# A change to a kernel

A Trainium2 kernel in raw Bass. Each change is traced through the code before it is run; then its result is given, and at the end why.

## The inputs

From the reference program:

~~~python
D_MODEL = 1024
BATCH = 1
SEQ = 512
DEPTH = 1
DEC_BATCH = 1
DEC_SEQ = 64
PAST_LEN = 512
CHUNK = 64
N_META = 16
HEAD_DIM = 64
A_HEADS = 4
B_HEADS = 8
A_WIDTH = A_HEADS * 2 * HEAD_DIM
B_WIDTH = B_HEADS * HEAD_DIM
MIX_WIDTH = A_WIDTH + B_WIDTH
QKV_WIDTH = 3 * MIX_WIDTH
ROT_DIM = HEAD_DIM // 4
ROPE_THETA = 500000.0
Q_BLOCK = 128
N_KEYS = 128
N_EXPERTS = N_KEYS * N_KEYS
PEER_HEADS = 8
PEER_TOPK = 16
D_KEY = 256
TOKEN_BLOCK = 256
EPS = 1e-6
NEG_BIG = -1e30
kernel_name = 'hybrid_diffattn_stickbreak_peer_stream'
_drawn_inputs = setup_inputs
def setup_inputs(seed: int = 0) -> dict:
    key = jax.random.key(seed)
    ks = jax.random.split(key, 19)
    nrm = lambda k, shape, scale=1.0: jax.random.normal(k, shape, jnp.float32) * scale
    t_cache = N_META + PAST_LEN
    return {
        'x_prompt': nrm(ks[0], (BATCH, SEQ, D_MODEL)),
        'x_sample': nrm(ks[1], (DEC_BATCH, DEC_SEQ, D_MODEL)),
        'cache_a_k': nrm(ks[2], (DEPTH, DEC_BATCH, t_cache, A_HEADS, 2 * HEAD_DIM)),
        'cache_a_v': nrm(ks[3], (DEPTH, DEC_BATCH, t_cache, A_HEADS, 2 * HEAD_DIM)),
        'cache_b_k': nrm(ks[4], (DEPTH, DEC_BATCH, t_cache, B_HEADS, HEAD_DIM)),
        'cache_b_v': nrm(ks[5], (DEPTH, DEC_BATCH, t_cache, B_HEADS, HEAD_DIM)),
        'meta_tokens': nrm(ks[6], (N_META, D_MODEL)),
        'g_attn': 1.0 + nrm(ks[7], (DEPTH, D_MODEL), 0.02),
        'w_qkv': nrm(ks[8], (DEPTH, D_MODEL, QKV_WIDTH), D_MODEL ** -0.5),
        'diff_lambda': nrm(ks[9], (DEPTH, 4, HEAD_DIM), 0.1),
        'a_norm_g': 1.0 + nrm(ks[10], (DEPTH, 2 * HEAD_DIM), 0.02),
        'b_norm_g': 1.0 + nrm(ks[11], (DEPTH, HEAD_DIM), 0.02),
        'w_o': nrm(ks[12], (DEPTH, MIX_WIDTH, D_MODEL), MIX_WIDTH ** -0.5),
        'g_ffn': 1.0 + nrm(ks[13], (DEPTH, D_MODEL), 0.02),
        'w_peer_q': nrm(ks[14], (DEPTH, D_MODEL, PEER_HEADS * D_KEY), D_MODEL ** -0.5),
        'peer_sub_keys': nrm(ks[15], (DEPTH, 2, N_KEYS, D_KEY // 2), (D_KEY // 2) ** -0.5),
        'peer_u': nrm(ks[16], (DEPTH, N_EXPERTS, D_MODEL), D_MODEL ** -0.5),
        'peer_v': nrm(ks[17], (DEPTH, N_EXPERTS, D_MODEL), PEER_HEADS ** -0.5),
        'g_final': 1.0 + nrm(ks[18], (D_MODEL,), 0.02),
    }
def setup_inputs(seed=0):
    import zlib
    import numpy as np
    out = dict(_drawn_inputs(seed))
    spreads = {}
    factors = {'diff_lambda': 3.393,
     'a_norm_g': 3.286,
     'b_norm_g': 3.03,
     'g_ffn': 8.462,
     'g_final': 8.307}
    for name, (base, spread) in spreads.items():
        noise = np.random.default_rng([zlib.crc32(name.encode()), seed]).standard_normal(out[name].shape)
        drawn = base * np.exp(spread * noise) if base else spread * noise
        out[name] = __import__('jax').numpy.asarray(drawn.astype(out[name].dtype))
    for name, factor in factors.items():
        out[name] = (out[name] * factor).astype(out[name].dtype)
    return out
~~~

## The kernel

This version passes the check below. Parts that the changes do not touch are left out, as marked.

~~~python
from contextlib import ExitStack
import numpy as np
import concourse.bass as bass
from concourse import mybir
F32 = mybir.dt.float32
F32R = mybir.dt.float32r
U32 = mybir.dt.uint32
ALU = mybir.AluOpType
ACT = mybir.ActivationFunctionType
AX_X = mybir.AxisListType.X
P = 128
D = 1024
KC = D // P
N_META, SEQ, DEC, PAST = 16, 512, 64, 512
HD = 64
AH, BH = 4, 8
KP = N_META + SEQ
T = KP + DEC
TQ = SEQ + DEC
HQ = TQ // 2
HT = T // 2
# ... lines 22 to 24 left out
SCALE = HD ** -0.5
NEG = -1e30
LOWEST = -3.0e38
N_QKV, N_WO, N_PQ = 24, 8, 16
B_WO = N_QKV
B_PQ = B_WO + N_WO
# ... lines 31 to 39 stand in the diff
NG_A, NG_B = 128, 64
HEADS, TOPK = 8, 16
PAIRS = HEADS * TOPK
# ... lines 43 to 89 left out
STORED = N_EXP - KEPT
V_TILES = [*range(N_EXP - KEPT // 2, N_EXP), *range(STORED, N_EXP - KEPT // 2), *range(STORED)]
C_ID, C_TRI, C_ONE, C_SEL, C_TWO, C_MASK, C_NEG, C_IOTA = (P * n for n in range(8))
C_IOTA16 = 8 * P
C_EPS = C_IOTA16 + TOPK
C_W = C_EPS + 1
N_HEADS = AH + BH
# ... lines 97 to 100 left out
Q_FROM = [0, 112, 240, 368, 496]
# ... lines 102 to 112 left out
N_BP = N_BU // 2
B_LAG = 2
PROBS = 4
# ... lines 116 to 121 stand in the diff
A_MAPS = [4, 2, 2, 1]
def a_maps(s):
    return s // 4 * sum(A_MAPS) + sum(A_MAPS[:s % 4])
def mean_tile(c):
    return A_AT + 4 * c + 5
# ... lines 127 to 132 left out
def bass_hybrid_step(nc, x_t, consts, tables, gains, lam_p, cache_k, cache_v, cache_vt, w_tiles, sub_keys,
# ... lines 134 to 137 left out
    with ExitStack() as ctx:
        base = [16512]
        def at(name, shape, dt, off):
            return nc.alloc_sbuf_tensor_at(name, shape, dt, offset=off)
# ... lines 142 to 147 left out
        def sem(name):
            return ctx.enter_context(nc.semaphore(name))
        xh_off = base[0]
# ... lines 151 to 157 left out
        stat = fixed("stat", [P, 16])
# ... lines 159 to 164 left out
        m0_hi = fixed("m0_hi", [P, KC, T], F32R)
        m0_lo = fixed("m0_lo", [P, KC, T], F32R)
        region = base[0]
        assert region <= 229344 - 121472
        off = region
        qkv = at("qkv", [P, 24, T], F32, off)
# ... lines 171 to 177 stand in the diff
        norm_off = off
        off += 4 * 4096
        k_cache = at("k_cache", [P, 8, T], F32, off)
# ... lines 181 to 187 stand in the diff
        nrs = at("nrs", [P, T], F32, norm_off + 2 * T * 4)
        ntmp = at("ntmp", [P, 2, T], F32, norm_off + 4 * T * 4)
        sq_sum = at("sq_sum", [P, T], F32, norm_off + 3 * T * 4)
        n1_off = region + 24 * T * 4
        nsq1 = at("nsq1", [P, 2, T], F32, n1_off)
        sq_sum1 = at("sq_sum1", [P, T], F32, n1_off + 2 * T * 4)
        nrs1 = at("nrs1", [P, 8], F32, n1_off + 3 * T * 4)
        off = m0_off
# ... lines 196 to 199 left out
                off += LOG_BUFS[u] * 2 * U_COLS[u] * 4
        assert off <= region
        wt_a = at("wt_a", [P, 5, P], F32, xh_off)
# ... lines 203 to 208 stand in the diff
        md_lo = at("md_lo", [P, KC, ND], F32R, region + KC * ND * 4)
        ring_off = [region + 2 * KC * ND * 4 + 4096 * k for k in range(3)] + [m0_off + 4096 * k for k in range(4)]
        ring = [at(f"ring{k}", [P, D], F32, ring_off[k]) for k in range(RING_V)]
        raw_u = [raw[:, 0], raw[:, 1]] + [at(f"raw{k}", [P, KC, P], F32, m0_off + 8192 + 4096 * (k - 2))[:] for k in (2, 3)]
        mq_hi = at("mq_hi", [P, KC, TQ], F32R, m0_off)
        mq_lo = at("mq_lo", [P, KC, TQ], F32R, m0_off + KC * TQ * 4)
# ... lines 215 to 230 left out
        off = norm_off + 6 * T * 4
# ... lines 232 to 277 left out
        ss = at("ss", [P, 16], F32, xh_off + 16384)
        ps = ctx.enter_context(nc.psum_tensor("ps", [P, 8, 512], F32))
# ... lines 280 to 282 left out
        ones, sel = cst[:, C_ONE:C_ONE + P], cst[:, C_SEL:C_SEL + N_HEADS * KC]
        two = cst[:, C_TWO:C_TWO + HD]
        negm, iota = cst[:, C_NEG:C_NEG + P], cst[:, C_IOTA:C_IOTA + P]
        iota16, eps = cst[:, C_IOTA16:C_IOTA16 + TOPK], cst[:, C_EPS:C_EPS + 1]
# ... lines 287 to 293 stand in the diff
        half_done = sem("half_done")
        free_qkv, free_wo, free_pq = sem("free_qkv"), sem("free_wo"), sem("free_pq")
        norm_sems = {n: {k: sem(f"{n}_{k}") for k in ("sq", "added", "sum", "std", "rs", "x", "hi", "lo") if k != no}
                     for n, no in (("n1", "x"), ("n2", "rs"))}
# ... lines 298 to 301 left out
        rope_step, rope_done = sem("rope_step"), sem("rope_done")
        lam_in_s = sem("lam_in_s")
        samples_copied = sem("samples_copied")
# ... lines 305 to 311 left out
        ak_stored, bkv_stored = sem("ak_stored"), sem("bkv_stored")
        av_stored = [sem(f"av_stored{h}") for h in range(AH)]
# ... lines 314 to 338 left out
        MULT, ADD, SUB = ALU.mult, ALU.add, ALU.subtract
# ... lines 340 to 369 left out
        def _(sp):
# ... lines 371 to 375 left out
            def load_tile(n):
                sp.wait_ge(w_split, n + 1)
                w = QKV_TILES[n] if n < N_QKV else n
# ... lines 379 to 382 left out
                    load_tile(0)
            def move_out(p):
                w = QKV_TILES[p]
# ... lines 386 to 398 stand in the diff
                    sp.dma_start(kv_out[w // 4 - 2][:, w % 4, :], qkv[:, w, :]).then_inc(bkv_stored, 16)
            for n in range(1, N_QKV + 2):
                load_tile(n)
# ... lines 402 to 498 left out
            for n, (b, m) in enumerate(FIN):
# ... lines 500 to 503 left out
        def _(pool):
            pool.wait_ge(x_in[KC - 1], 16)
            pool.dma_start(lam_in[:], lam_p.partition_broadcast(P)).then_inc(lam_in_s, 16)
            pool.dma_start(tab[:], tables).then_inc(tables_in, 16)
# ... lines 508 to 532 stand in the diff
                    nc.gpsimd.tensor_copy(k_cache[:, 4 + c, KP:T], qkv[:, w, KP:T]).then_inc(samples_copied, 1)
            pool.wait_ge(bkv_stored, 16 * 8)
            pool.wait_ge(ak_stored, 16 * 4)
            pool.wait_ge(half_done, 4 + 2 * B_PQ)
            pool.dma_start(subk[:], sub_keys).then_inc(subk_in, 16)
            pool.wait_ge(norm_sems["n2"]["lo"], KC)
            pool.dma_start(g_bc[:], g_rows[0, :].partition_broadcast(P)).then_inc(bc_in, 16)
            for s, (table, blk, k) in enumerate(OPS):
# ... lines 541 to 553 left out
        def _(pe):
            pe.sem_inc(half_done, 4)
            def tile(n, slot, bank, hi, lo, col, width, ready, chunk=None, beside=None):
                pe.wait_ge(w_split, n + 3)
                for h in range(2):
                    ready(h)
                    c0 = col + h * width
                    m = 0
                    for kc in range(KC):
                        if chunk is not None and h == 0:
                            chunk(kc)
                        for w, x in ((w_hi, hi), (w_hi, lo), (w_lo, hi)):
                            mm = nc.tensor.matmul(ps[:, bank + h, 0:width], w[:, slot, kc, :],
                                                  x[:, kc, c0:c0 + width], start=(m == 0), stop=(m == 23))
                            m += 1
                            if m == 24:
                                mm.then_inc(half_done, 1)
                            if beside is not None:
                                beside(24 * h + m - 1)
            def spread(name, bank, w, r, factor):
                for b in range(5):
                    m = min(P, w - P * b)
                    o = 512 * bank + P * b
                    mm = nc.tensor.matmul(psf[:, o:o + m], factor(b, m), ident[0:m, 0:m], start=True, stop=True)
# ... lines 578 to 588 stand in the diff
                w = (8 if c < 4 else 16) + c
                pe.wait_ge(free_qkv, evicted(w))
                if c or tail:
                    pe.wait_ge(vt_taken, 2 * c + tail)
                if n > A_AT:
                    pe.wait_ge(nm_ln, 2 * len([j for j in range(AH) if mean_tile(j) < n + tail]))
                    pe.wait_ge(a_prob, a_maps(min(NA, n - A_AT)))
                if not tail:
                    for kt in range(4):
                        mm = nc.tensor.transpose(ps[:, 5, kt * P:(kt + 1) * P], qkv[:, w, kt * P:(kt + 1) * P], ident)
                else:
                    pe.wait_ge(caches_in, 48)
                    pe.wait_ge(samples_copied, samples_upto(w))
                    nc.tensor.transpose(ps[0:80, 5, 0:P], qkv[:, w, 512:T], ident)
                    mm = nc.tensor.transpose(ps[0:80, 5, P:2 * P], vs_t[:, c, :], ident)
                mm.then_inc(vt_done, 1)
            def a_scores(s):
                h, kind = s // 4, s % 4
                if s == 0:
# ... lines 608 to 614 stand in the diff
                    pe.wait_ge(nm_ln, 2 * h)
                if kind == 3:
                    pe.wait_ge(caches_in, 48)
                    pe.wait_ge(samples_copied, samples_upto(4 + h))
                for i, o, w in A_SUB[kind]:
                    for b0 in range(0, w, 512):
                        n = min(512, w - b0)
                        for m in range(2):
                            r = slice(HD * m, HD * m + HD)
                            if kind < 3:
                                dst = ps[:, 2 + 2 * m + b0 // 512, o:o + n]
                                q, k = qkv[r, h, N_META + P * i:N_META + P * (i + 1)], qkv[r, 4 + h, b0:b0 + n]
                            else:
                                dst = ps[r, 2 + b0 // 512, 0:n]
# ... lines 629 to 632 left out
            def a_turn(s):
                kind, main = s % 4, A_MAIN[s % 4]
                pe.wait_ge(a_w, s + 1)
                if s:
                    pe.wait_ge(a_wt, s)
                    pe.wait_ge(a_out, s)
                    pe.wait_ge(nm_ln, 2 * len([c for c in range(AH) if mean_tile(c) <= A_AT + s]))
# ... lines 640 to 746 left out
            def b_values(first):
# ... lines 748 to 755 left out
                for g, (kind, kt, o, n) in enumerate(GROUPS[u]):
                    rows = K_ROWS[kt]
                    for idx in pair:
                        h = b_at(idx)[0]
                        r, vc = 64 * (h % 2), 512 + 64 * h
                        if kind == "s":
                            v = vb_cache[:, kt, 64 * h:64 * h + 64] if kt < 4 else v_nat[0:80, 5, vc:vc + 64]
                            dst, start = ps[r:r + 64, 7, 0:64], kt == 0
                        else:
                            v = v_nat[0:rows, kt, vc:vc + 64]
                            dst, start = ps[r:r + 64, 6, Q_FROM[kt]:512], kt == 4
                        mm = nc.tensor.matmul(dst, v, prob[0:rows, idx % PROBS, o:o + n], start=start, stop=True,
                                              skip_group_check=True)
                        if g == len(GROUPS[u]) - 1:
# ... lines 770 to 780 stand in the diff
                        a_scores(n - A_AT)
                    if i in (16, 42) and n in V_COLS:
                        turn_values(n, V_COLS[n], i // 42)
                    if i == 28 and 0 <= n - A_AT - 1 < NA:
                        a_values(n - A_AT - 1)
                    for c in range(AH):
                        if i == 22 and n == mean_tile(c):
                            pe.wait_ge(vt_taken, 2 * len([m for m in V_COLS if m <= n]) - (n in V_COLS))
                            pe.wait_ge(a_wt, min(NA, 4 * c + 5))
                            means(c, 5, 6)
                    if i == 30 and n == N_QKV - 2:
                        pe.wait_ge(b_consts, 1)
                        pe.wait_ge(caches_in, 48)
                        pe.wait_ge(samples_copied, samples_upto(16))
                        pe.wait_ge(free_qkv, evicted(12))
                        pe.wait_ge(a_prob, a_maps(NA))
                        pe.wait_ge(nm_ln, 2 * AH)
                        pe.wait_ge(vt_taken, 16)
# ... lines 799 to 811 stand in the diff
                    if j == 4 * (c - AH) + 9:
                        b_means(c, 0)
                if j < N_BP:
                    if j == 2:
                        pe.wait_ge(free_qkv, 2 * N_QKV)
                        pe.wait_ge(samples_copied, len(SAMPLED))
# ... lines 818 to 820 left out
                for c in range(AH, KC - 1):
                    if j == 4 * (c - AH) + 10:
# ... lines 823 to 859 left out
            for u in range(N_PQ):
                slot = u % 2
                pe.wait_ge(w_split, B_PQ + u + 3)
                for h in range(2):
                    pe.wait_ge(free_pq, 2 * u + h + 1)
                    for kc in range(KC):
                        if u == 0 and h == 0:
                            pe.wait_ge(mq_lo_done, kc + 1)
                        for j, (w, x) in enumerate(((w_hi, mq_hi), (w_hi, mq_lo), (w_lo, mq_hi))):
                            mm = nc.tensor.matmul(ps[:, 2 * slot + h, 0:HQ], w[:, slot, kc, :],
                                                  x[:, kc, h * HQ:(h + 1) * HQ],
# ... lines 871 to 877 stand in the diff
                        pe.wait_ge(rs_kept, 1)
                        for b in range(3):
                            mm = nc.tensor.matmul(ps[:, 7, P * b:P * b + P], rs_keep[:, b:b + 1].broadcast_to((P, P)),
                                                  ident, start=True, stop=True)
                        mm.then_inc(factored["n2"], 1)
# ... lines 883 to 885 left out
            pe.wait_ge(norm_sems["n2"]["lo"], KC)
# ... lines 887 to 959 left out
        def _(act):
# ... lines 961 to 966 left out
            n1 = norm_sems["n1"]
            for c in range(KC):
                act.wait_ge(x_in[c], 16)
                nc.scalar.mul(m0_hi[:, c, :], xh[:, c, :], gn[:, G_ATTN + c:G_ATTN + c + 1]).then_inc(n1["hi"], 1)
                if c == 1:
                    hi_part(0, 0, 1)
            for c in range(KC):
                if c >= 2:
                    act.wait_ge(n1["added"], c - 1)
                nc.scalar.square(nsq1[:, c % 2, :], xh[:, c, :]).then_inc(n1["sq"], 1)
                if c == 3:
# ... lines 978 to 984 stand in the diff
                act.wait_ge(vt_done, 2 * c + tail + 1)
                if not tail:
                    dst, src = v_nat[:, 0:4, P * c:P * c + P], ps[:, 5, 0:512]
                else:
                    dst, src = v_nat[0:80, 4:6, P * c:P * c + P], ps[0:80, 5, 0:2 * P]
                nc.scalar.copy(dst, src.rearrange("p (k c) -> p k c", c=P)).then_inc(vt_taken, 1)
            def a_exps(s):
# ... lines 992 to 994 left out
                if s % 4 == 3:
                    nc.scalar.activation(p_a[:, 0, :], psf[:, 1024:1024 + T], ACT.Exp, bias=stat[:, 0:1],
                                         accum_out=stat[:, 4:5]).then_inc(a_prob, 1)
                    return
                for t, (_, o, w) in enumerate(A_SUB[s % 4]):
                    for m in range(2):
                        k = 2 * t + m
                        nc.scalar.activation(p_a[:, m, o:o + w], ps_maps[:, m, o:o + w], ACT.Exp, bias=stat[:, k:k + 1],
                                             accum_out=stat[:, 4 + k:5 + k]).then_inc(a_prob, 1)
            def a_turned(s):
# ... lines 1005 to 1008 left out
                if kind == 3:
                    nc.scalar.copy(wt_a[:, 0:4, 0:HD], ps[:, 6, 0:4 * HD].rearrange("p (k q) -> p k q", q=HD))
                    nc.scalar.copy(wt_a[0:80, 4, 0:HD], ps[0:80, 6, 4 * HD:5 * HD]).then_inc(a_wt, 1)
# ... lines 1012 to 1016 left out
            def a_given(s):
# ... lines 1018 to 1020 left out
                nc.scalar.copy(qkv[:, 8 + s // 4, q0:q0 + n], ps[:, 7, 256:256 + n]).then_inc(a_out, 1)
            def nm_square(c):
                if c < AH:
                    act.wait_ge(a_out, 4 * c + 4)
                else:
                    act.wait_ge(b_out, c - AH + 1)
                    act.wait_ge(ak_stored, 16 * AH)
                nc.scalar.square(qkv[:, c, 0:TQ], merged(c)).then_inc(nm_sq, 1)
            def nm_log(c, src, o, n):
                nc.scalar.activation(qkv[:, c, o:o + n], src, ACT.Ln, bias=eps,
                                     scale=1.0 / (P if c < AH else HD)).then_inc(nm_ln, 1)
            def nm_logs(c, bank, tail):
                act.wait_ge(nm_sum, c + 1 if c < AH else 2 * c - 3)
                for b, o, n in ((bank, 0, 512), (tail, 512, TQ - 512)):
                    nm_log(c, ps[:, b, 0:n], o, n)
            def nm_half(c, half):
                act.wait_ge(nm_sum, 2 * c - 3 + half)
                nm_log(c, ps[:, 7, HD:HD + HQ], HQ * half, HQ)
            def nm_factor(c):
                act.wait_ge(nm_ln, 2 * c + 2)
                nc.scalar.activation(qkv[:, c, 0:TQ], qkv[:, c, 0:TQ], ACT.Exp, scale=-0.5).then_inc(nm_fac, 1)
            def nm_high(c):
                act.wait_ge(nm_x, c + 1)
                nc.scalar.copy(wo_hi[:, c, 0:TQ], merged(c)).then_inc(nm_hi, 1)
# ... lines 1045 to 1132 left out
                    act.wait_ge(norm_sems["n2"]["added"], c - 1)
                nc.scalar.square(nsq[:, c % 2, 0:TQ], x).then_inc(norm_sems["n2"]["sq"], 1)
# ... lines 1135 to 1148 left out
            for u in range(N_PQ):
                n = B_PQ + u
                hi_part(n + 1, (u + 1) % 2, (n + 1) // 2 + 1)
                for h in range(2):
# ... lines 1153 to 1156 left out
                    if h == 0 and u == 0:
                        act.wait_ge(norm_sems["n2"]["sum"], 1)
                        nc.scalar.activation(nrs[:, 0:5], ps[:, 4, 0:5], ACT.Sqrt, bias=eps,
                                             scale=1.0 / D).then_inc(norm_sems["n2"]["std"], 1)
                        act.wait_ge(rs_kept, 1)
                    if h == 0 and 1 <= u <= KC:
                        c = u - 1
                        act.wait_ge(norm_sems["n2"]["x"], c + 1)
                        nc.scalar.copy(md_hi[:, c], ntmp[:, c % 2, 0:ND]).then_inc(norm_sems["n2"]["hi"], 1)
# ... lines 1166 to 1168 left out
            def take_residual(hb):
# ... lines 1170 to 1172 left out
                dst = h_stage[b][:, o:o + 512] if b < 3 else x_n[:, b - 3, o:o + 512]
                nc.scalar.copy(dst, ps[:, 6 + hb % 2, :]).then_inc(ht_taken, 1)
# ... lines 1175 to 1197 left out
            for i in range(N_EXP):
# ... lines 1199 to 1224 left out
                dst = act_st[:, i % 4] if i < STORED else acts(V_TILES.index(i))
                nc.scalar.activation(dst, ps[:, i % 2, 0:ND], ACT.Gelu).then_inc(act_done, 1)
# ... lines 1227 to 1265 left out
        def _(dve):
            TT, TS = nc.vector.tensor_tensor, nc.vector.tensor_scalar
            def lo_part(n, slot, src=None):
                dve.wait_ge(hi_ready, n + 1)
                TT(w_lo[:, slot], raw[:, slot] if src is None else src, w_hi[:, slot].bitcast(F32), SUB).then_inc(w_split, 1)
            def add_squares(name, c, squares, total, w):
                n = norm_sems[name]
# ... lines 1273 to 1275 left out
                TT(total[:, 0:w], squares[:, 0, 0:w] if c == 1 else total[:, 0:w], squares[:, c % 2, 0:w],
                   ADD).then_inc(n["added"], 1)
            def lambdas():
                dve.wait_ge(lam_in_s, 16)
                lp = lam_in[:].rearrange("p (a b d) -> p a b d", a=2, b=2)
                TT(lp[:, :, 0, :], lp[:, :, 0, :], lp[:, :, 1, :], MULT).then_inc(lam_step, 1)
                dve.wait_ge(lam_step, 1)
                nc.vector.tensor_reduce(lam[:, 0:2], lp[:, :, 0, :], AX_X, ADD).then_inc(lam_step, 1)
                dve.wait_ge(lam_exp, 1)
                TT(lam[:, 4:5], lam[:, 3:4], lam[:, 2:3], SUB).then_inc(lam_step, 1)
                dve.wait_ge(lam_step, 3)
                TS(lam[:, 5:6], lam[:, 4:5], -LAM_INIT, None, ADD).then_inc(lam_step, 1)
                TS(gn[:, G_A:G_A + 1], gn[:, G_A:G_A + 1], 1.0 - LAM_INIT, None, MULT).then_inc(lam_step, 1)
                dve.wait_ge(lam_step, 5)
                nc.vector.memset(lam[0:HD, 6:7], 1.0)
                nc.vector.tensor_copy(lam[HD:P, 6:7], lam[HD:P, 5:6]).then_inc(lam_step, 1)
                dve.wait_ge(lam_step, 6)
            dve.wait_ge(consts_in, 32)
            n1 = norm_sems["n1"]
            for c in range(KC):
                dve.wait_ge(n1["hi"], c + 1)
                nc.vector.scalar_tensor_tensor(m0_lo[:, c, :], xh[:, c, :], gn[:, G_ATTN + c:G_ATTN + c + 1],
                                               m0_hi[:, c, :].bitcast(F32), MULT, SUB).then_inc(n1["lo"], 1)
                if c == 1:
                    lo_part(0, 0)
            for c in range(1, KC):
                add_squares("n1", c, nsq1, sq_sum1, T)
                if c == 3:
                    lo_part(1, 1)
            dve.wait_ge(n1["std"], 2)
            for m, o, n in ((P, 0, 4), (T - 4 * P, 4, 1)):
                nc.vector.reciprocal(nrs1[0:m, o:o + n], nrs1[0:m, o:o + n]).then_inc(n1["rs"], 1)
            dve.wait_ge(factored["n1"], 1)
            nc.vector.tensor_copy(factor1[:], psf[:, 512 * 6:512 * 6 + T]).then_inc(factor1_ready, 1)
            dve.wait_ge(factor1_ready, 1)
            k_step = 0
            def a_step_done(ins):
                nonlocal k_step
# ... lines 1314 to 1316 left out
            def a_greatest(s):
                dve.wait_ge(a_s, 2 * s + 2)
                if s % 4 == 3:
                    nc.vector.tensor_reduce(stat[:, 0:1], psf[:, 1024:1024 + T], AX_X, ALU.max, negate=True).then_inc(a_neg, 1)
# ... lines 1321 to 1332 left out
            def a_combine(s):
# ... lines 1334 to 1337 left out
                if kind == 3:
                    TS(w_two[:], two, stat[:, 8:9], lam[:, 6:7], MULT, MULT).then_inc(a_w, 1)
# ... lines 1340 to 1344 left out
                for t, (_, o, w) in enumerate(subs):
                    last = nc.vector.scalar_tensor_tensor(p_a[:, 0, o:o + w], p_a[:, 1, o:o + w], stat[:, 12 + t:13 + t],
                                                          p_a[:, 0, o:o + w], MULT, ADD)
                last.then_inc(a_w, 1)
            def nm_scaled(c):
                dve.wait_ge(nm_fac, c + 1)
                nc.vector.scalar_tensor_tensor(merged(c), merged(c), gn[:, G_A:G_A + 1] if c < AH else gn[:, G_B:G_B + 1],
                                               qkv[:, c, 0:TQ], MULT, MULT).then_inc(nm_x, 1)
            def nm_low(c):
                dve.wait_ge(nm_hi, c + 1)
# ... lines 1355 to 1366 stand in the diff
                    lo_part(u + 1, (u + 1) % 2)
                if 0 <= s < NA:
                    a_greatest(s)
                take_half(u, 0)
                if 0 <= s < NA:
                    a_combine(s)
                for c in range(AH):
                    if u == mean_tile(c) + 1:
# ... lines 1375 to 1380 stand in the diff
            def softplus(idx):
                dve.wait_ge(b_ln, idx + 1)
                for rows, o, n in UNITS[b_at(idx)[1]]:
                    t = t_abs[idx % 4][0:rows, o:o + n]
                    last = nc.vector.scalar_tensor_tensor(t, ps[0:rows, bank_of(idx), o:o + n], 0.0, t, ALU.max, ADD)
# ... lines 1386 to 1405 left out
            def b_taken(c):
                dve.wait_ge(b_av, 8 * c + 8)
                if c >= 1:
                    dve.wait_ge(nm_ln, 2 * (AH + c))
# ... lines 1410 to 1412 left out
                nc.vector.tensor_copy(qkv[:, 20 + c, KP:T], ps[:, 7, 0:64]).then_inc(b_out, 1)
# ... lines 1414 to 1429 left out
            def route_low(c):
                dve.wait_ge(mq_hi_done, c + 1)
                nc.vector.scalar_tensor_tensor(mq_lo[:, c], xh[:, c, N_META:T], gn[:, G_FFN + c:G_FFN + c + 1],
                                               mq_hi[:, c].bitcast(F32), MULT, SUB).then_inc(mq_lo_done, 1)
            for u in range(N_WO):
                lo_part(B_WO + u + 1, (u + 1) % 2)
                for h in range(2):
                    dve.wait_ge(half_done, 2 * (B_WO + u) + h + 5)
                    dst = xh[:, u, N_META + h * HQ:N_META + (h + 1) * HQ]
                    dve.wait_ge(x_in[u], 32)
                    TT(dst, ps[:, 2 * (u % 2) + h, 0:HQ], dst, ADD).then_inc(free_wo, 1)
# ... lines 1441 to 1468 left out
            n2 = norm_sems["n2"]
            def dense_low(c):
                dve.wait_ge(n2["hi"], c + 1)
                TT(md_lo[:, c], ntmp[:, c % 2, 0:ND], md_hi[:, c].bitcast(F32), SUB).then_inc(n2["lo"], 1)
            for u in range(N_PQ):
                lo_part(B_PQ + u + 1, (u + 1) % 2)
                if u == 0:
                    dve.wait_ge(n2["std"], 1)
                    nc.vector.reciprocal(rs_keep[:, 0:5], nrs[:, 0:5]).then_inc(rs_kept, 1)
                if 1 <= u <= KC:
                    c = u - 1
                    dve.wait_ge(factored["n2"], 1)
                    if c >= 2:
                        dve.wait_ge(n2["lo"], c - 1)
                    nc.vector.scalar_tensor_tensor(ntmp[:, c % 2, 0:ND], xh[:, c, N_META:N_META + ND],
                                                   gn[:, G_FFN + c:G_FFN + c + 1], ps[:, 7, 0:ND],
                                                   MULT, MULT).then_inc(n2["x"], 1)
# ... lines 1486 to 1578 left out
            def gates_of(s):
# ... lines 1580 to 1586 left out
                if s in (RT_A, RT_B):
                    nc.vector.scalar_tensor_tensor(idx_b[:] if s == RT_B else idx_a[:], routed[:, s, 0, 0:n], float(P),
                                                   routed[:, s, 1, 0:n], MULT, ADD).then_inc(idx_ready, 1)
# ... lines 1590 to 1598 left out
            def gathered(s):
# ... lines 1600 to 1604 left out
                if s == N_U:
                    dve.wait_ge(gl_done, 2)
                    TT(actg[:, 0], actg[:, 0], routed[:, RT_A, 2, :], MULT)
                    TT(actg[:, 1, 0:PAIRS // 2], actg[:, 1, 0:PAIRS // 2],
                       routed[:, RT_B, 2, 0:PAIRS // 2], MULT).then_inc(gl_gated, 1)
# ... lines 1610 to 1615 left out
                dst, by = acc[:, blk, k % 2], actg[:, blk, k:k + 1]
                if s == N_U:
                    dve.wait_ge(v_done, KEPT // 2)
                if k < 2:
                    TS(dst, rows, by, None, MULT).then_inc(gath_used, 1)
                else:
                    dve.wait_ge(gath_used, s - 1)
                    nc.vector.scalar_tensor_tensor(dst, rows, by, dst, MULT, ADD).then_inc(gath_used, 1)
            def normed_rows():
# ... lines 1625 to 1627 left out
                for blk in range(2):
                    nc.vector.scalar_tensor_tensor(x_n[:, blk], x_n[:, blk], rs_keep[:, 3 + blk:4 + blk],
                                                   g_bc[:], MULT, MULT).then_inc(xn_ready, 1)
# ... lines 1631 to 1648 left out
            def product(i):
# ... lines 1650 to 1657 left out
                TT(p, p, g_in[grp % 2][:, :, V_TILES[i] % GL_TILES, :], MULT).then_inc(p_made, 1)
            def p_low(i):
                if i in SPLIT:
# ... lines 1661 to 1664 left out
                    TT(p_lo[:, q % 3], acts(i), p_hi[:, q % 3].bitcast(F32), SUB).then_inc(p_ready, 1)
            def v_low(i):
                if i in SPLIT:
# ... lines 1668 to 1671 left out
                    TT(v_lo[q % 2], v_buf[i % V_SLOTS][:], v_hi[q % 2].bitcast(F32), SUB).then_inc(v_ready, 1)
# ... lines 1673 to 1678 left out
            for i in range(N_EXP):
# ... lines 1680 to 1685 left out
                for s in v_ops(i):
                    gathered(s)
                    if s == N_VB - 1:
                        dve.wait_ge(gath_used, N_VB)
                        TT(acc[:, 1, 0], acc[:, 1, 0], acc[:, 1, 1], ADD).then_inc(b_sum, 1)
                    if s == B_FOLD_OP:
                        dve.wait_ge(b_folded, 16)
                        dve.wait_ge(b_sum, 1)
                        TT(acc[0:64, 1, 0], acc[0:64, 1, 0], b_half[0:64], ADD).then_inc(b_sum, 1)
# ... lines 1695 to 1703 left out
            TT(h_fin[0:64, 4], h_fin[0:64, 4], acc[0:64, 1, 0], ADD).then_inc(y_sum, 1)
            dve.wait_ge(gath_used, N_OPS)
            fin(TT(acc[:, 0, 0], acc[:, 0, 0], acc[:, 0, 1], ADD))
            TT(h_fin[:, 3], h_fin[:, 3], acc[:, 0, 0], ADD).then_inc(y_sum, 1)
# ... lines 1708 to 1713 left out
            for n, (b, m) in enumerate(FIN):
# ... lines 1715 to 1717 left out
                nc.vector.scalar_tensor_tensor(h_fin[0:m, b], h_fin[0:m, b], ss[0:m, 8 + n:9 + n], g_bc[0:m],
                                               MULT, MULT).then_inc(y_ready, 1)
def constants():
# ... lines 1721 to 1725 left out
    for j in range(KC):
        for d in range(P):
            head = j if j < 4 else 4 + 2 * (j - 4) + d // HD
            c[d, C_SEL + N_HEADS * j + head] = 1.0 / (P if j < 4 else HD)
    half = HD // 8
    d = np.arange(P)
    c[:, C_TWO:C_TWO + HD] = k % HD == np.arange(HD)[None, :]
    c[:, C_MASK:C_MASK + P] = k < m
    c[:, C_NEG:C_NEG + P] = np.where(k < m, 0, NEG)
    c[:, C_IOTA:C_IOTA + P] = m
    c[:, C_IOTA16:C_IOTA16 + TOPK] = np.arange(TOPK)
# ... lines 1737 to 1748 stand in the diff
    import concourse.bacc as bacc
    from concourse.bass_utils import run_bass_kernel_spmd
    consts, tab = constants()
    x = np.concatenate([meta_tokens, x_prompt[0], x_sample[0]], axis=0)
    x_t = x.T.reshape(KC, P, T).transpose(1, 0, 2)
    col = lambda g: np.asarray(g).reshape(-1, P).T
    gains = np.concatenate([col(g_attn[0]), col(g_ffn[0]), col(g_final), col(a_norm_g[0]),
                            np.concatenate([b_norm_g[0], b_norm_g[0]]).reshape(P, 1)], axis=1)
    def k_t(c):
        return np.asarray(c).reshape(KP, 4, P).transpose(2, 1, 0)
    cache_k = np.concatenate([k_t(cache_a_k[0, 0]), k_t(cache_b_k[0, 0])], axis=1)
# ... lines 1760 to 1789 left out
~~~

## The check

Each version is built for the chip and then run in the instruction-level simulator with its race detector on. The run must end, and the outputs must be finite and agree with the reference within bounds. A version can fail by a data race, a semaphore race, a deadlock, NaN or inf, wrong values, a read of memory that it has not written, or a refusal by the build. The simulator fills memory that was never written with NaN and refuses most reads of bytes that still belong to an earlier tile.

## Change 1, to the kernel above

~~~diff
--- before.py
+++ after.py
@@ -31,9 +31,8 @@
 B_U = B_PQ + N_PQ
 N_EXP = 128
 QKV_TILES = [0, 4, 8, 1, 5, 9, 2, 6, 10, 3, 7, 11, 20, 21, 22, 23, 16, 12, 17, 13, 18, 14, 19, 15]
-ROPED = [w for w in QKV_TILES if w < 8]
 SAMPLED = [w for w in QKV_TILES if w // 4 in (1, 2, 4, 5)]
-V_COLS = {3: 0, 7: 1, 11: 2, 15: 3, 16: 4, 17: 5, 19: 6, 20: 7}
+V_COLS = {4: 0, 7: 1, 11: 2, 15: 3, 16: 4, 17: 5, 19: 6, 20: 7}
 def evicted(w):
     return 2 * QKV_TILES.index(w) + 2
 ND = 384
@@ -116,6 +115,7 @@
 def b_at(idx):
     return 2 * (idx // 8) + idx % 2, idx % 8 // 2
 A_AT = 4
+FIRST_BANK = [0, 2, 4, 0]
 NA = 4 * AH
 A_SUB = [[(0, 0, 144), (1, 144, 272)], [(2, 0, 400)], [(3, 0, 528)], [(4, 0, T)]]
 A_MAIN = [3, 3, 4, 4]
@@ -171,7 +171,7 @@
         off += 24 * T * 4
         v_nat = at("v_nat", [P, 6, 1024], F32, off)
         off += 6 * 4096
-        rtmp = at("rtmp", [P, T], F32, off)
+        r_own = at("r_own", [HD, T], F32, off)
         vs_t = at("vs_t", [P, 8, 80], F32, off + T * 4)
         factor1 = at("factor1", [P, T], F32, off + T * 4 + 2560)
         vb_cache = at("vb_cache", [P, 4, 512], F32, off + 8192)
@@ -181,7 +181,7 @@
         wo_hi = at("wo_hi", [P, KC, T], F32R, region)
         wo_lo = at("wo_lo", [P, KC, T], F32R, off)
         off += 8 * T * 4
-        tab = at("tab", [P, 2, T], F32, off)
+        tab = at("tab", [HD, 2, T], F32, off)
         off += 2 * T * 4
         assert off <= 229344
         nsq = at("nsq", [P, 2, T], F32, norm_off)
@@ -203,6 +203,7 @@
         va_cache = at("va_cache", [P, 4, 512], F32, xh_off + 2560)
         p_a = at("p_a", [P, 2, T], F32, xh_off + 10752)
         w_two = at("w_two", [P, HD], F32, xh_off + 10752 + 2 * T * 4)
+        r_rot = at("r_rot", [HD, T], F32, xh_off + 10752 + 2 * T * 4 + 256)
         t_abs = [at(f"t_abs{k}", [P, 512], F32, xh_off + 2048 * k) for k in range(4)]
         prob = at("prob", [P, PROBS, 512], F32, xh_off + 10752)
         md_hi = at("md_hi", [P, KC, ND], F32R, region)
@@ -287,7 +288,7 @@
         consts_in, x_in = sem("consts_in"), [sem(f"x_in{c}") for c in range(KC)]
         factored = {n: sem(f"{n}_factored") for n in ("n1", "n2")}
         tables_in, caches_in, va_cache_in = sem("tables_in"), sem("caches_in"), sem("va_cache_in")
-        rtmp_clear, rot_in = sem("rtmp_clear"), sem("rot_in")
+        rot_in, rot_back = sem("rot_in"), sem("rot_back")
         raw_in = [sem(f"raw_in{k}") for k in range(RAW_SLOTS)]
         hi_ready = sem("hi_ready")
         w_split = sem("w_split")
@@ -386,13 +387,23 @@
                 if w // 4 == 3:
                     return
                 sp.wait_ge(free_qkv, evicted(w))
+                if w < 4:
+                    return
                 if w < 8:
-                    sp.wait_ge(rtmp_clear, 1)
-                    if ROPED.index(w):
-                        sp.wait_ge(rope_done, ROPED.index(w))
-                    for r in (0, HD):
-                        sp.dma_start(rtmp[r:r + 8, :], qkv[r + 8:r + 16, w, :]).then_inc(rot_in, 16)
-                        sp.dma_start(rtmp[r + 8:r + 16, :], qkv[r:r + 8, w, :]).then_inc(rot_in, 16)
+                    h = w - 4
+                    if h:
+                        sp.wait_ge(rot_back, 64 * h)
+                    for t, c in enumerate((h, 4 + h)):
+                        for m in range(2):
+                            o, r = 32 * t + 16 * m, HD * m
+                            sp.dma_start(r_own[o:o + 16, :], qkv[r:r + 16, c, :]).then_inc(rot_in, 16)
+                            sp.dma_start(r_rot[o:o + 8, :], qkv[r + 8:r + 16, c, :]).then_inc(rot_in, 16)
+                            sp.dma_start(r_rot[o + 8:o + 16, :], qkv[r:r + 8, c, :]).then_inc(rot_in, 16)
+                    sp.wait_ge(rope_done, h + 1)
+                    for t, c in enumerate((h, 4 + h)):
+                        for m in range(2):
+                            o, r = 32 * t + 16 * m, HD * m
+                            sp.dma_start(qkv[r:r + 16, c, :], r_own[o:o + 16, :]).then_inc(rot_back, 16)
                 elif w < 12:
                     sp.dma_start(kv_out[1][:, w - 8, :], qkv[:, w, :]).then_inc(av_stored[w - 8], 16)
                 else:
@@ -508,25 +519,16 @@
             pool.dma_start(k_cache[:, :, 0:KP], cache_k).then_inc(caches_in, 16)
             pool.dma_start(vs_t[:, :, 0:N_META], cache_vt).then_inc(caches_in, 16)
             pool.dma_start(vb_cache[:], cache_v[:, :, 512:1024]).then_inc(caches_in, 16)
-            nc.gpsimd.memset(rtmp[:], 0.0).then_inc(rtmp_clear, 1)
             pool.wait_ge(norm_sems["n1"]["sq"], KC)
             pool.wait_ge(norm_sems["n1"]["lo"], KC)
             pool.dma_start(va_cache[:], cache_v[:, :, 0:512]).then_inc(va_cache_in, 16)
-            pool.wait_ge(tables_in, 16)
             for w in QKV_TILES:
                 c = w % 4
                 pool.wait_ge(free_qkv, evicted(w))
-                if w < 8:
-                    k = ROPED.index(w)
-                    pool.wait_ge(rot_in, 64 * k + 64)
-                    nc.gpsimd.tensor_tensor(qkv[:, w, :], qkv[:, w, :], tab[:, 0, :], MULT).then_inc(rope_step, 1)
-                    nc.gpsimd.tensor_tensor(rtmp[:], rtmp[:], tab[:, 1, :], MULT).then_inc(rope_step, 1)
-                    pool.wait_ge(rope_step, 2 * k + 2)
-                    nc.gpsimd.tensor_tensor(qkv[:, w, :], qkv[:, w, :], rtmp[:], ADD).then_inc(rope_done, 1)
-                    if w >= 4:
-                        pool.wait_ge(rope_done, k + 1)
-                        nc.gpsimd.tensor_copy(k_cache[:, c, KP:T], qkv[:, w, KP:T]).then_inc(samples_copied, 1)
-                        pool.dma_start(kv_out[0][:, c, :], qkv[:, w, :]).then_inc(ak_stored, 16)
+                if w // 4 == 1:
+                    pool.wait_ge(rot_back, 64 * c + 64)
+                    nc.gpsimd.tensor_copy(k_cache[:, c, KP:T], qkv[:, w, KP:T]).then_inc(samples_copied, 1)
+                    pool.dma_start(kv_out[0][:, c, :], qkv[:, w, :]).then_inc(ak_stored, 16)
                 elif w // 4 in (2, 5):
                     nc.gpsimd.tensor_copy(vs_t[:, c + w // 20 * 4, N_META:80], qkv[:, w, KP:T]).then_inc(samples_copied, 1)
                 elif w // 4 == 4:
@@ -578,11 +580,11 @@
                 mm.then_inc(factored[name], 1)
             def split_of(name):
                 return lambda kc: pe.wait_ge(norm_sems[name]["lo"], kc + 1)
-            def stat(name, squares, w):
+            def stat(name, squares, w, bank):
                 pe.wait_ge(norm_sems[name]["added"], KC - 1)
                 for b in range(5):
                     m = min(P, w - P * b)
-                    mm = nc.tensor.matmul(ps[0:m, 4, b:b + 1], squares[:, P * b:P * b + m], ones[:, 0:1],
+                    mm = nc.tensor.matmul(ps[0:m, bank, b:b + 1], squares[:, P * b:P * b + m], ones[:, 0:1],
                                           start=(b == 0), stop=True, skip_group_check=True)
                 return mm
             def turn_values(n, c, tail):
@@ -608,7 +610,7 @@
                     pe.wait_ge(free_qkv, 8)
                 else:
                     pe.wait_ge(a_prob, a_maps(s))
-                pe.wait_ge(rope_done, 2 * h + 2)
+                pe.wait_ge(rot_back, 64 * h + 64)
                 if kind == 2:
                     pe.wait_ge(vt_taken, 2 * len([n for n in V_COLS if n < A_AT + s]))
                 if kind == 2 and h >= 1:
@@ -770,11 +772,14 @@
                             mm.then_inc(b_av, 1)
             def projection(n):
                 def ready(h):
-                    if n >= 2:
-                        pe.wait_ge(free_qkv, 2 * (n - (2 if n < 5 else 1)) + h + 1)
+                    if n >= 3:
+                        pe.wait_ge(free_qkv, h + 1 if n == 3 else 2 * n + h - 1)
                 def beside(i):
                     if n == 1 and i == 23:
-                        stat("n1", sq_sum1, T).then_inc(norm_sems["n1"]["sum"], 1)
+                        stat("n1", sq_sum1, T, 7).then_inc(norm_sems["n1"]["sum"], 1)
+                    if n == 2 and i == 23:
+                        pe.wait_ge(norm_sems["n1"]["rs"], 2)
+                        spread("n1", 6, T, 1, lambda b, m: nrs1[0:m, b:b + 1].broadcast_to((m, P)))
                     if i == 3 and 0 <= n - A_AT - 1 < NA:
                         a_turn(n - A_AT - 1)
                     if i == 10 and 0 <= n - A_AT < NA:
@@ -799,13 +804,10 @@
                         b_logits(0)
                     if i == 20 and n == N_QKV - 1:
                         b_logits(2)
-                tile(n, n % 2, 2 * (n % 2) if n < A_AT else 0, m0_hi, m0_lo, 0, HT, ready,
+                tile(n, n % 2, FIRST_BANK[n] if n < A_AT else 0, m0_hi, m0_lo, 0, HT, ready,
                      chunk=split_of("n1") if n == 0 else None, beside=beside)
             pe.wait_ge(consts_in, 32)
             for n in range(N_QKV):
-                if n == 2:
-                    pe.wait_ge(norm_sems["n1"]["rs"], 2)
-                    spread("n1", 6, T, 1, lambda b, m: nrs1[0:m, b:b + 1].broadcast_to((m, P)))
                 projection(n)
             for j in range(2, N_BP + B_LAG + 1):
                 for c in range(AH, KC - 1):
@@ -871,7 +873,7 @@
                                                   start=(kc == 0 and j == 0), stop=(kc == KC - 1 and j == 2))
                     mm.then_inc(half_done, 1)
                     if h == 0 and u == 0:
-                        stat("n2", sq_sum, TQ)
+                        stat("n2", sq_sum, TQ, 4)
                         nc.tensor.matmul(ps[64:P, 4, 4:5], sq_sum[:, 4 * P:TQ], ones[:, 0:1], start=False, stop=True,
                                          skip_group_check=True).then_inc(norm_sems["n2"]["sum"], 1)
                     if h == 0 and u == 1:
@@ -978,7 +980,7 @@
                     hi_part(1, 1, 1)
             act.wait_ge(n1["sum"], 1)
             for m, o, n in ((P, 0, 4), (T - 4 * P, 4, 1)):
-                nc.scalar.activation(nrs1[0:m, o:o + n], ps[0:m, 4, o:o + n], ACT.Sqrt, bias=eps[0:m],
+                nc.scalar.activation(nrs1[0:m, o:o + n], ps[0:m, 7, o:o + n], ACT.Sqrt, bias=eps[0:m],
                                      scale=1.0 / D).then_inc(n1["std"], 1)
             nc.scalar.preload_act_table_set("natural_log_exp_and_others")
             def take_values(c, tail):
@@ -1355,12 +1357,18 @@
                 TT(wo_lo[:, c, 0:TQ], merged(c), wo_hi[:, c, 0:TQ].bitcast(F32), SUB).then_inc(nm_lo, 1)
             def take_half(u, h):
                 dve.wait_ge(half_done, 2 * u + h + 5)
-                dst, src = qkv[:, QKV_TILES[u], h * HT:(h + 1) * HT], ps[:, (2 * (u % 2) if u < A_AT else 0) + h, 0:HT]
+                dst, src = qkv[:, QKV_TILES[u], h * HT:(h + 1) * HT], ps[:, (FIRST_BANK[u] if u < A_AT else 0) + h, 0:HT]
                 f = factor1[:, h * HT:(h + 1) * HT]
                 if QKV_TILES[u] // 4 in (0, 3):
                     nc.vector.scalar_tensor_tensor(dst, src, SCALE, f, MULT, MULT).then_inc(free_qkv, 1)
                 else:
                     TT(dst, src, f, MULT).then_inc(free_qkv, 1)
+            def rope(h):
+                dve.wait_ge(rot_in, 192 * h + 192)
+                TT(r_own[:], r_own[:], tab[:, 0, :], MULT).then_inc(rope_step, 1)
+                TT(r_rot[:], r_rot[:], tab[:, 1, :], MULT).then_inc(rope_step, 1)
+                dve.wait_ge(rope_step, 2 * h + 2)
+                TT(r_own[:], r_own[:], r_rot[:], ADD).then_inc(rope_done, 1)
             for u in range(N_QKV):
                 s = u - A_AT
                 if u >= 1:
@@ -1375,6 +1383,10 @@
                         nm_scaled(c)
                     if u == mean_tile(c) + 2:
                         nm_low(c)
+                if u % 3 == 2 and u < 3 * AH:
+                    if u == 2:
+                        dve.wait_ge(tables_in, 16)
+                    rope(u // 3)
                 take_half(u, 1)
                 if u == 2:
                     lambdas()
@@ -1737,12 +1749,11 @@
     c[:, C_EPS] = EPS
     inv = (np.float32(500000.0) ** (-np.arange(half, dtype=np.float32) * np.float32(2.0) / np.float32(2 * half)))
     ang = np.arange(T, dtype=np.float32)[None, :] * inv.astype(np.float32)[:, None]
-    tab = np.zeros((P, 2, T), np.float32)
-    tab[:, 0] = 1
-    for j in range(P):
-        if d[j] % HD < 2 * half:
-            tab[j, 0] = np.cos(ang[d[j] % half])
-            tab[j, 1] = np.sin(ang[d[j] % half]) * (-1 if d[j] % HD < half else 1)
+    tab = np.zeros((HD, 2, T), np.float32)
+    for j in range(HD):
+        r = j % (2 * half)
+        tab[j, 0] = np.cos(ang[r % half])
+        tab[j, 1] = np.sin(ang[r % half]) * (-1 if r < half else 1)
     return c, tab
 def kernel(x_prompt, x_sample, cache_a_k, cache_a_v, cache_b_k, cache_b_v, meta_tokens, g_attn, w_qkv,
            diff_lambda, a_norm_g, b_norm_g, w_o, g_ffn, w_peer_q, peer_sub_keys, peer_u, peer_v, g_final):
~~~

### Trace

1. The diff in order.
- `ROPED` goes; `V_COLS` key 3 becomes 4; `FIRST_BANK = [0, 2, 4, 0]` is new.
- `rtmp` becomes `r_own [HD, T]`, `tab` shrinks to 64 partitions, and `r_rot` is placed in the xh area.
- `rtmp_clear` goes and `rot_back` is new.
- SP `move_out`: q tiles only wait. K tiles issue 12 DMAs in (`rot_in` +192), wait for `rope_done`, and issue 4 DMAs back (`rot_back` +64).
- Pool loses the memset and the rope, and waits on `rot_back` before the copy and the K store.
- `stat` takes a bank: 7 for n1, 4 for n2. `a_scores` waits on `rot_back`.
- `ready` has new counts. `spread("n1", ...)` moves from before `projection(2)` into `beside` of tile 2 at i == 23.
- ACT reads n1's sums from bank 7. DVE `take_half` uses `FIRST_BANK`, and `rope(h)` runs at u = 2, 5, 8, 11.
- The host's `tab` has 64 rows.

2. Space and lifetime of `r_rot`. It starts at xh_off + 10752 + 4736 + 256 = xh_off + 15744 and ends at 18112. xh takes 8*592*4 = 18944 bytes, so it fits. `w_two` ends at 15744, so the two do not overlap. Does a DMA write it while x is still read? The first write follows `evicted(4)` = 4, and the evictions follow the `factor1` copy, hence n1's sums over all chunks of xh. The n1 `lo` loop comes earlier on DVE, and tile 0's matmuls need every `lo` through `split_of`. Closed.

3. Rope rows. Tile t, half m goes to rows 32t+16m, so four groups of 16 fill 64 rows. For `r_rot`, rows o..o+7 take r+8..r+15 and the next eight take r..r+7. The host rows use r = j % 16, cos of r % 8, and minus sin for r < 8. This matches the old table's signs. Both DVE inputs start at partition 0, so no operand pair crosses quadrants. The DRAM declaration of `tables` is left out, so its shape cannot be followed.

4. Rope counts. SP gives `rot_in` 12*16 = 192 per h, and DVE waits for 192h+192. `rope_step` gains 2 per h and is waited at 2h+2. `rope_done` gains 1 per h. SP waits for h+1 before the DMAs back, and for 64h of `rot_back` before refilling. All four are full totals, and h+1's increments cannot start before h's have all landed. For h = 3 the values are 768, 8, 4 and 256. Closed.

5. Consumers of the roped rows. s = 0 at n = 4 waits for `rot_back` 64, from rope(0) at u = 2. s = 4 at n = 8 waits for 128, from rope(1) at u = 5. s = 12 at n = 16 waits for 256, from rope(3) at u = 11. Pool's `64 * c + 64` has the same totals. Whether SP's block on `rope_done` can starve DVE of a tile depends on which p follows `load_tile(n)`. That call is left out.

6. Banks. Tile 0 uses 0,1; tile 1 uses 2,3; tile 2 uses 4,5; tile 3 uses 0,1. At n = 3 `ready` waits for h+1, which is tile 0's half. At n = 4 it waits for 7+h, which is tile 3's half. At n = 23 it waits for 45+h, which is tile 22's half. Value turn 0 moves to n = 4 and reads position 2 after `evicted(8)` = 6, which also frees bank 5. Score set 0 waits for `free_qkv` 8 and has at most 416 columns, so it uses banks 2 and 4. Closed.

7. Bank 7 holds n1's sums in columns 0..4, and `spread` covers bank 6 and 80 columns of bank 7. Does it overwrite sums not yet read? It follows `pe.wait_ge(norm_sems["n1"]["rs"], 2)`. Those increments come from reciprocals after `std` 2, which are ACT's reads of bank 7. The `start` of b == 0 clears the bank's bits as the Trainium skill's PSUM page describes, and the other columns then overwrite. At i = 23 tile 2's half 0 has stopped and half 1 has not begun. Closed for memory.

8. The new place of `spread` is inside `tile(2, ...)`, and the first line there is `pe.wait_ge(w_split, n + 3)`, so w_split must be at least 5 before `spread` is issued. Who supplies the fifth count?

Before the main loop DVE runs `lo_part(0, 0)` at c == 1 and `lo_part(1, 1)` at c == 3, each +1 on w_split. It then runs `dve.wait_ge(n1["std"], 2)`, the two reciprocals, and `dve.wait_ge(factored["n1"], 1)`. That stretch is printed without a gap.

The starting value of w_split is set in unprinted lines, but the passing version fixes it. Tile 1 must pass `w_split >= 4`, because `stat("n1", ...)` is issued inside tile 1 at i == 23, and DVE has given only two counts by its `std` wait. The start is therefore at least 2. With a start of 3, tile 0's wait for 3 would pass before w_lo had been written, which the checked version could not survive. The start is 2, and the value is 4 after `lo_part(1, 1)`.

9. Where does tile 2's split stand? In the loop it is `if u >= 1: lo_part(u + 1, (u + 1) % 2)`. At u = 0 nothing is split; at u = 1 it is `lo_part(2, 0)`, which would raise w_split to 5. On DVE this comes after `dve.wait_ge(factored["n1"], 1)`, after the `factor1` copy, and after `take_half(0, 0)` and `take_half(0, 1)`.

`factored["n1"]` is incremented only by the last matmul of `spread("n1", ...)`, through `mm.then_inc(factored[name], 1)`. In the old order PE issued it after tile 1 and before `projection(2)`, where w_split 4 was enough.

10. Running the start by hand. PE passes tile 0 (w_split 3) and tile 1 (w_split 4), issuing `stat` in tile 1. ACT waits for `sum` 1 and gives `std` 2. DVE gives `rs` 2 and blocks at factored n1 >= 1. PE reaches tile 2 and blocks at w_split >= 5 with the value 4. ACT can split the high part of tile 2, but its increment is `hi_ready`, not w_split. SP waits for evictions, Pool for `evicted(0)` = 2, and neither increments w_split or `factored`.

Could `ready` or the matmuls of half 0 free the cycle? No, they follow the same w_split wait. DVE waits for PE and PE waits for DVE, on every schedule.

11. Weighing. The storage, bank and rope changes close where the printed lines reach. The SP ordering in step 5 and the DRAM shape in step 3 stay unseen. The moved `spread` closes a cycle: `factored["n1"]` sits behind w_split 5, and w_split 5 sits behind `factored["n1"]`. It is met before any rope or attention work and does not depend on timing. The forecast is a hang at tile 2 of the first projection.

Verdict before the run: it deadlocks (chance of passing: 3 in 100).

### Result

The version deadlocked.

~~~text
DeadlockException: Deadlock detected!
simulate(): machine quiescent with 41 timeline(s) still parked — deadlock:
  core 0 I-12887: parked on SemWait { wait: SyncWait { sync_type: semaphore, id: 116, ant_name: Some("raw_in0"), wait_mode: sem_ge_imm, wait_value: Some(48), wait_reg: None }, receive_overhead_ns: 4 }
  core 0 I-1358: parked on SemWait { wait: SyncWait { sync_type: semaphore, id: 123, ant_name: Some("free_qkv"), wait_mode: sem_ge_imm, wait_value: Some(2), wait_reg: None }, receive_overhead_ns: 8 }
  core 0 I-16001: parked on SemWait { wait: SyncWait { sync_type: semaphore, id: 109, ant_name: Some("n1_factored"), wait_mode: sem_ge_imm, wait_value: Some(1), wait_reg: None }, receive_overhead_ns: 7 }
  core 0 I-194: parked on SemWait { wait: SyncWait { sync_type: semaphore, id: 121, ant_name: Some("w_split"), wait_mode: sem_ge_imm, wait_value: Some(5), wait_reg: None }, receive_overhead_ns: 0 }
  core 0 I-3060: parked on SemWait { wait: SyncWait { sync_type: semaphore, id: 121, ant_name: Some("w_split"), wait_mode: sem_ge_imm, wait_value: Some(5), wait_reg: None }, receive_overhead_ns: 29 }
[cut]
~~~

## Trying a fix

Steps 8 to 10 found this. `n1_factored` parked at 1 is DVE's wait; of the two `w_split` waits for 5, one is tile 2's in PE. `lo_part(2, 0)` must precede the `factored["n1"]` wait, which keeps `spread` inside tile 2.

~~~diff
--- before.py
+++ after.py
@@ -1308,4 +1308,5 @@
             for m, o, n in ((P, 0, 4), (T - 4 * P, 4, 1)):
                 nc.vector.reciprocal(nrs1[0:m, o:o + n], nrs1[0:m, o:o + n]).then_inc(n1["rs"], 1)
+            lo_part(2, 0)
             dve.wait_ge(factored["n1"], 1)
             nc.vector.tensor_copy(factor1[:], psf[:, 512 * 6:512 * 6 + T]).then_inc(factor1_ready, 1)
@@ -1372,5 +1373,5 @@
             for u in range(N_QKV):
                 s = u - A_AT
-                if u >= 1:
+                if u >= 2:
                     lo_part(u + 1, (u + 1) % 2)
                 if 0 <= s < NA:
~~~

`w_split` reaches 5 before DVE waits for `spread`, and later totals stay the same because the loop skips that split. The wait for `raw_in0` 48 shows that the high part of tile 2 had likely been made already. The sum behind `std` follows tile 0, so slot 0 of `w_lo` is free. The remaining risk is the unprinted order of SP's loads and `move_out`, where a wait for `rope_done` could block a later tile. Chance of passing: 84 in 100.

The patched version passed the check.

The run confirms that with `lo_part(2, 0)` ahead of the wait the cycle is gone; on a chip the patched version was not run. The patch cures the fault: each tile is still split once, `lo_part(3, 1)` stays at u == 2, and no part of the change is given up. Putting the split before the reciprocals would also break the cycle. The order of SP and the finished high part rested on left-out lines.

## Why change 1 failed

The deciding rule comes from the code: a wait cannot end when its increment lies behind the waiter's own later work, through whatever other engine the chain runs. Before the change `spread` stood outside any tile, where no wait for a later split preceded it. A chip would hang too: the Trainium skill's page on debugging hangs names unsatisfiable semaphore waits as a cause.

The trace in hindsight. Steps 8 and 9 and the cycle between PE and DVE in step 10 decided it, and they hold.

Step 10's "SP waits for evictions" is likely false. `load_tile(4)` needs `w_split` >= 5, and the message parks two timelines on that value, PE and most likely SP. The parked `raw_in0` >= 48 fits a wait in ACT for a third load into slot 0 that was never issued. The engines are not named, and SP lies behind the same cycle either way.

Step 3 left the DRAM shape of `tables` open and step 5 left the SP order open, both on left-out lines. The patched version's pass settles both for the simulator. The other counts hold on recount.

To carry over. When a producer is moved later in its engine's order, as here into a tile's matmul loop, list the waits that now stand before it and check that none needs a count which comes, directly or through other engines, only after a wait for the moved instruction.
